# A change to a kernel

A Trainium2 kernel in raw Bass. Each change is traced through the code before it is run; then its result is given, and at the end why.

## The inputs

From the reference program:

~~~python
D_MODEL = 1024
BATCH = 1
SEQ = 512
DEPTH = 2
N_MEM = 256
EPS = 1e-6
HEAD_DIM = 128
RET_HEADS = D_MODEL // (2 * HEAD_DIM)
RET_DK = HEAD_DIM
RET_DV = HEAD_DIM
RET_CHUNK = 128
ROPE_BASE = 10000.0
HG_HEADS = D_MODEL // (2 * HEAD_DIM)
HG_DK = HEAD_DIM
HG_DV = HEAD_DIM
HG_CHUNK = 64
F_FLOOR = 1e-6
DSA_HEADS = D_MODEL // HEAD_DIM
DSA_HD = HEAD_DIM
DSA_BRANCHES = ((128, 1), (512, 4), (2048, 16))
DSA_BLOCK = 128
REL_BUCKETS = 32
REL_MAX_DIST = 2048
XA_HEADS = 4
XA_HD = D_MODEL // XA_HEADS
D_FF = ((8 * D_MODEL // 3 + 127) // 128) * 128
CONV_W = 3
N_EVEN = (DEPTH + 1) // 2
N_ODD = DEPTH // 2
EV_SIZES = (RET_HEADS * RET_DK, RET_HEADS * RET_DK, RET_HEADS * RET_DV, RET_HEADS * RET_DV,
            HG_HEADS * HG_DK, HG_HEADS * HG_DK, HG_HEADS * HG_DV, HG_HEADS * HG_DV)
EV_IN = sum(EV_SIZES)
EV_OUT = RET_HEADS * RET_DV + HG_HEADS * HG_DV
OD_IN = 3 * DSA_HEADS * DSA_HD
OD_OUT = DSA_HEADS * DSA_HD
HEAD_DIM_2 = 64
D_ATTN = D_MODEL // 2
def setup_inputs(seed=0):
    out = dict(first_inputs(seed))
    for name, value in second_inputs(seed + 1).items():
        if name != "x":
            out[name + "_2"] = value
    return out
def setup_inputs(seed=0):
    import zlib
    import numpy as np
    out = dict(_drawn_inputs(seed))
    spreads = {}
    factors = {'ev_ret_norm_g': 3.48,
     'ev_hg_norm_g': 3.3,
     'od_q_norm_g': 8.0,
     'od_k_norm_g': 8.0,
     'xa_norm_g': 8.0,
     'xa_mem_norm_g': 6.813,
     'xa_q_norm_g': 8.0,
     'xa_k_norm_g': 8.0,
     'ffn_conv_b': 4.454,
     'q_norm_g_2': 21.444,
     'k_norm_g_2': 8.0,
     'norm_ffn_g_2': 3.242,
     'pool_scale_2': 3.101}
    for name, (base, spread) in spreads.items():
        noise = np.random.default_rng([zlib.crc32(name.encode()), seed]).standard_normal(out[name].shape)
        drawn = base * np.exp(spread * noise) if base else spread * noise
        out[name] = jnp.asarray(drawn.astype(out[name].dtype))
    for name, factor in factors.items():
        out[name] = (out[name] * factor).astype(out[name].dtype)
    return out
~~~

## The kernel

This version passes the check below. Parts that the changes do not touch are left out, as marked.

~~~python
import contextlib
import math
import numpy as np
import concourse.bass as bass
from concourse import mybir
F32 = mybir.dt.float32
F32R = mybir.dt.float32r
I32 = mybir.dt.int32
ALU = mybir.AluOpType
ACT = mybir.ActivationFunctionType
AX = mybir.AxisListType
P = 128
S = 512
M = 256
D = 1024
KT = D // P
ST = S // P
# ... lines 18 to 21 left out
UNIT = 2048
# ... lines 23 to 42 left out
HG_CHUNK = 64
E_W = 640
CHAIN_2, CHAIN_P = 111, 12
def tables():
    t = np.arange(S, dtype=np.float32)
    half = P // 2
# ... lines 49 to 58 left out
    for half_block in (4, 8, 16, 32, 64):
        two = 2 * half_block
# ... lines 61 to 91 left out
def wait(eng, sem, v):
    if not isinstance(v, int) or v > 0:
        eng.wait_ge(sem, v)
class Counts:
    def __init__(self, eng, chain_sem=None):
        self.eng, self.sem = eng, chain_sem
# ... lines 98 to 104 left out
        self.nrm = Pos()
# ... lines 106 to 117 left out
    def link(self, ins):
        ins.then_inc(self.sem, 1)
        self.chain.off += 1
        self.eng.wait_ge(self.sem, self.chain.v)
    @contextlib.contextmanager
    def repeat(self, n, **per):
        before = {k: (pos.base, pos.off) for k, pos in self.all.items()}
# ... lines 125 to 134 left out
def program(nc, a, out, scratch):
    ctx = contextlib.ExitStack()
    with ctx:
        WS_T = 44
        base = (nc.sbuf_base + 31) // 32 * 32
        ws = ctx.enter_context(nc.sbuf_tensor("ws", [P, WS_T, S], F32))
# ... lines 141 to 144 left out
        def sem(name):
            return ctx.enter_context(nc.semaphore(name))
# ... lines 147 to 149 left out
        raw = sb("raw", [P, 2, UNIT])
# ... lines 151 to 180 left out
        psS = ctx.enter_context(nc.psum_tensor("psS", [P, 2, S], F32))
        psT = ctx.enter_context(nc.psum_tensor("psT", [P, 2, S], F32))
        st = psS[:, 0, 0:64]
        QR, KR, V0, RG, SD, GQ, KEY, CUM, GI, GG, DEC, RST = 0, 4, 8, 12, 16, 19, 23, 27, 31, 35, 39, 43
        ROT = 16
        OS, XC, OS2 = QR, KR, KEY
        ZA, ZB, DD, SX2, SX1, RO = 0, 4, 8, 12, 16, 39
        MEMT, MH, ML, KX, MV, XQ, XP, XPT = 0, 4, 8, 12, 16, 20, 28, 32
        XOL, XOH = 0, 36
        OQ, OK, OV, OE, OP, OPT = 0, 8, 16, 24, 32, 36
# ... lines 191 to 196 stand in the diff
        hsx1 = flat(SX1, 2).rearrange("p (h m c) -> p h m c", h=4, m=2)
        memt = flat(MEMT, 4).rearrange("p (k c) -> p k c", c=M)
        kx = flat(KX, 4).rearrange("p (k c) -> p k c", c=M)
        mH = wsr[:, MH:MH + 4, :].rearrange("p a b -> p (a b)").rearrange("p (k c) -> p k c", c=M)
        mL = wsr[:, ML:ML + 4, :].rearrange("p a b -> p (a b)").rearrange("p (k c) -> p k c", c=M)
        xv = flat(MV, 4).rearrange("p (t c) -> p t c", c=D)
        xpt = flat(XPT, 4).rearrange("p (h k q) -> p h k q", h=2, k=2)
        ov = flat(OV, 8).rearrange("p (t c) -> p t c", c=D)
        opt = flat(OPT, 8).rearrange("p (h k q) -> p h k q", h=2, k=4)
        fpt = flat(FPT, 8).rearrange("p (h k q) -> p h k q", h=2, k=4)
# ... lines 207 to 212 left out
        raw_in = [sem("raw_in0"), sem("raw_in1")]
        wh_ready, wl_ready = sem("wh_ready"), sem("wl_ready")
        job_done, job_free, piece_done = sem("job_done"), sem("job_free"), sem("piece_done")
        act_read = sem("act_read")
        sq_ready, sq_used = sem("sq_ready"), sem("sq_used")
        ms_ready, rs_ready = sem("ms_ready"), sem("rs_ready")
        diag_ready, rb_ready = sem("diag_ready"), sem("rb_ready")
        sum_ready, rh_ready, rl_ready = sem("sum_ready"), sem("rh_ready"), sem("rl_ready")
        taps_ready, prod_ready, f_raw = sem("taps_ready"), sem("prod_ready"), sem("f_raw")
        tn_ready, nh_ready, nl_ready = sem("tn_ready"), sem("nh_ready"), sem("nl_ready")
        s_done, mx_ready, p_exp, p_ready = sem("s_done"), sem("mx_ready"), sem("p_exp"), sem("p_ready")
        t_done, pt_ready = sem("t_done"), sem("pt_ready")
        x_in, par_in, table_in = sem("x_in"), sem("par_in"), sem("table_in")
        mem_in, e_in, pinv_in = sem("mem_in"), sem("e_in"), sem("pinv_in")
        consts = sem("consts")
        dve_chain, act_chain, pool_chain = sem("dve_chain"), sem("act_chain"), sem("pool_chain")
        kv_ready, keys_ready = sem("kv_ready"), sem("keys_ready")
        out_done = sem("out_done")
# ... lines 231 to 237 stand in the diff
        bias_sub, bias_exp, bias_sum, bias_ln, bias_row, bias_out = (
            sem("bias_sub"), sem("bias_exp"), sem("bias_sum"), sem("bias_ln"),
            sem("bias_row"), sem("bias_out"))
        lb_sub, lb_exp = sem("lb_sub"), sem("lb_exp")
        act_y, act_g, ffn_h, ffn_ready = sem("act_y"), sem("act_g"), sem("ffn_h"), sem("ffn_ready")
        pd_ready, pdh_ready, pdl_ready = sem("pd_ready"), sem("pdh_ready"), sem("pdl_ready")
        cv_ready, cvh_ready, cvl_ready = sem("cv_ready"), sem("cvh_ready"), sem("cvl_ready")
        mg_ready, mgh_ready, mgl_ready = sem("mg_ready"), sem("mgh_ready"), sem("mgl_ready")
        JOBS_ALL = sum(JOBS_1) + 2 * JOBS_2
        def col1(l, name, i, n=1):
            o = P1[name][0] + i
            return par1[:, l, o:o + n]
# ... lines 250 to 252 left out
        def col2(name, i, n=1):
            o = P2[name][0] + i
            return pc[:, o:o + n]
        LAYER = dict(job=JOBS_2, unit=UNITS_2, sq=12, stat=4, bc=10, row=32, rw=16, sm=2, hd=FT // 2, piece=8,
                     lay=1, ar=14, mg=8, mh=4)
# ... lines 258 to 276 stand in the diff
            def take_unit():
                pe.wait_ge(wl_ready, c.unit.v + 1)
            def take_job():
                pe.wait_ge(job_free, c.job.v + 1)
            def end_job(mm):
# ... lines 282 to 304 left out
            def token_major(op, ntt=ST):
                take_unit()
                take_job()
                for tt in range(ntt):
                    for k in range(KT):
                        mm = passes(G[:, c.job.p * 2 + tt // 2, (tt % 2) * 256:(tt % 2) * 256 + 256],
                                    k * 256, k * 256 + 256, op, k, slice(tt * P, tt * P + P),
                                    k == 0, k == KT - 1, swap=True)
                end_job(mm)
                c.unit.off += 1
            def normed(k):
                pe.wait_ge(nl_ready, c.nrm.v + k + 1)
            def stats(kind, m, ntt=ST, npairs=4):
                if m == 0:
                    wait(pe, ms_ready, c.stat.v)
# ... lines 320 to 340 left out
            def total():
                pe.wait_ge(sum_ready, c.sm.v + 1)
                wait(pe, ms_ready, c.stat.v)
# ... lines 344 to 390 left out
            def attention(rows, nk, probs, score, pv, per_job, scores_read):
                pe.wait_ge(kv_ready, c.lay.v + 1)
                pe.wait_ge(ms_ready, c.stat.v)
                for s_ in range(rows + PV_LAG):
                    if s_ < rows:
                        wait(pe, scores_read, c.row.v + (s_ - 1))
                        score(s_).then_inc(s_done, 1)
                    r = s_ - LAG
                    if 0 <= r < rows:
                        pe.wait_ge(p_ready, c.row.v + (r + 1))
                        wait(pe, pt_ready, c.row.v + (r - 1))
# ... lines 402 to 415 left out
            h_op, m_op, a_op = (hH, hL), (mH, mL), (aH, aL)
# ... lines 417 to 431 left out
            pe.wait_ge(consts, 5)
# ... lines 433 to 447 left out
            for l in range(2):
                if l == 0:
# ... lines 450 to 457 left out
                    pe.wait_ge(job_free, c.job.v + 2)
                    for s_ in range(18):
                        if s_ < 16:
                            h, jb = s_ // 4, s_ % 4
                            wait(pe, rp_ready, s_ - 1)
# ... lines 463 to 474 left out
                    pe.wait_ge(job_free, c.job.v + 2)
                    for h in range(4):
                        wait(pe, xc_ready, h - 1)
                        pe.matmul(psS[:, h % 2, :], ones[:], ws[:, OS + h, :], start=True, stop=True)\
                            .then_inc(mean_done, 1)
                    pe.wait_ge(xc_ready, 4)
                    for m in range(2):
                        stats("tile", m, npairs=2)
# ... lines 483 to 488 stand in the diff
                        zq = ZB if lev == 0 else zk
                        for h in range(4):
                            n = lev * 4 + h
                            wait(pe, hm_ready, n - 1)
                            if lev == 0:
                                pe.wait_ge(ms_ready, c.stat.v)
                            k_, q_ = ws[:, zk + h, :], ws[:, zq + h, :]
                            if lev < 6:
                                parts = [(ct * P, ct * P, ct * P, P) for ct in range(4)]
                            elif lev == 6:
                                parts = [(m * P, 256 * m, 256 * m + P, P) for m in range(2)]
                            else:
                                parts = [(m * 256, m * P, 256, 256) for m in range(2)]
                            for o, ks, qs, w in parts:
# ... lines 503 to 511 stand in the diff
                        if h % 2 == 0:
                            take_job()
                        o = G[:, c.job.p * 2 + h % 2, :]
                        v = lambda tt: ws[:, GI + tt, h * P:h * P + P]
# ... lines 516 to 530 left out
                    residual(h_op, mem=True, operand=normed)
                    c.nrm.off += 8
                else:
# ... lines 534 to 555 left out
                    pe.wait_ge(job_free, c.job.v + 2)
                    residual(h_op, mem=True)
                pe.wait_ge(nl_ready, c.nrm.v + 8)
# ... lines 559 to 587 left out
                pe.wait_ge(job_free, c.job.v + 2)
                residual(xo_op, late=True)
                ffn()
            with c.repeat(2, **LAYER):
# ... lines 592 to 604 left out
                pe.wait_ge(job_free, c.job.v + 1)
# ... lines 606 to 664 left out
        def _(act):
            c = Counts(act, act_chain)
            activation = nc.scalar.activation
            def split(done=job_done, count=None):
                g = c.unit
                act.wait_ge(raw_in[g.p], (g.base + (g.off - g.p)) * 8 + 16)
                if count is not None:
                    act.wait_ge(done, count)
                activation(wH[:, g.p, :], raw[:, g.p, :], ACT.Copy).then_inc(wh_ready, 1)
                g.off += 1
            def step(read=None, unit=True):
                act.wait_ge(job_done, c.job.v + 1)
                g = G[:, c.job.p * 2:c.job.p * 2 + 2, :]
                if read:
                    read(g)
                c.job.off += 1
                if unit:
                    split(job_done, c.job.v)
            def square(src, w=S):
                wait(act, sq_used, c.sq.v - 1)
                activation(sq[:, c.sq.p, :, 0:w], src, ACT.Square).then_inc(sq_ready, 1)
                c.sq.off += 1
            def store(dst, func):
                def read(g):
                    activation(dst, g, func).then_inc(act_read, 1)
                    c.ar.off += 1
                return read
            def heads(oH, w=S, src=None):
                for k in range(len(oH)):
                    act.wait_ge(tn_ready, c.nrm.v + 1)
                    activation(oH[k], src(k) if src else tn[:, k % 2, 0:w], ACT.Copy).then_inc(nh_ready, 1)
                    c.nrm.off += 1
            h_tiles = [hH[:, k, :] for k in range(KT)]
            def residual(pieces=False, mem=None, gain=None):
# ... lines 699 to 703 left out
                for jj in range(4):
# ... lines 705 to 710 left out
                    act.wait_ge(job_free, c.job.v + 2)
# ... lines 712 to 750 left out
            def ffn(l, gain):
                def pair_step(i):
                    act.wait_ge(job_free, c.job.v + 3)
                    if l is not None:
                        for t in range(2):
                            ins = activation(sq[:, 0, t, :], tn[:, t, :], ACT.Identity,
                                             bias=par1[:, l, bass.ds(i * 2 + (P1["cb"][0] + t), 1)],
                                             scale=par1[:, l, bass.ds(i * 2 + (P1["cw"][0] + 2 * FT + t), 1)])
                        ins.then_inc(act_y, 1)
                    else:
                        activation(sq[:, 0], tn[:], ACT.Silu).then_inc(act_g, 1)
# ... lines 762 to 771 left out
                with c.repeat(FT // 2, job=2, unit=2, hd=1) as i:
                    pair_step(i)
                act.wait_ge(ffn_ready, c.hd.v + 1)
                residual(pieces=True, gain=gain)
            act.dma_start(rb33[0:32, :], a["rel_bias"]).then_inc(b33_in, 16)
# ... lines 777 to 788 stand in the diff
                act.wait_ge(lb_sub, 1)
                activation(lbt[:, 0:12], lbt[:, 0:12], ACT.Exp).then_inc(lb_exp, 1)
                act.wait_ge(bias_sum, 1)
                activation(bs, bs, ACT.Ln).then_inc(bias_ln, 1)
                act.wait_ge(bias_row, 1)
                act.dma_start(scratch.rearrange("h (p w) -> h p w", w=E_W + 1)[:, :, 0:E_W],
                              bs.unsqueeze(1).to_broadcast([8, P, E_W])).then_inc(bias_out, 16)
            for l in range(2):
                if l == 0:
                    for j in range(12):
                        if j in (6, 7):
                            step(store(ws[:, RG + 2 * (j - 6):RG + 2 * (j - 6) + 2, :], ACT.Silu))
                        elif j in (10, 11):
                            step(store(ws[:, CUM + 2 * (j - 10):CUM + 2 * (j - 10) + 2, :], ACT.Sigmoid))
# ... lines 803 to 806 left out
                        elif j == 3:
                            bias_exps()
                        elif j == 8:
                            act.wait_ge(bias_out, 16)
                    act.wait_ge(ln_in, 1)
                    activation(flat(CUM, 4), flat(CUM, 4), ACT.Ln).then_inc(ln_ready, 1)
# ... lines 813 to 815 left out
                        square(ws[:, XC + 2 * m:XC + 2 * m + 2, :])
                    step()
                    for lev in range(8):
                        z = flat(ZA if lev % 2 == 0 else ZB, 4)
                        act.wait_ge(he_in, lev + 1)
# ... lines 821 to 832 stand in the diff
                        act.wait_ge(job_free, c.job.v + 2)
                        square(ws[:, OS2 + 2 * m:OS2 + 2 * m + 2, :])
                    heads(h_tiles[4:8])
                else:
                    act.wait_ge(bias_out, 16)
# ... lines 838 to 845 left out
                    probs = lambda r: ws[:, OP + r % 4, 0:(r % ST + 1) * P]
                    attention(32, None, probs, lambda r: exp_plain(r, probs(r)),
                              copy_rows(opt, lambda r: r % ST + 1), lambda m: hH[:, 2 * m:2 * m + 2, :], 2)
                residual(mem=l)
                heads(h_tiles)
# ... lines 851 to 862 left out
            with c.repeat(2, chain=2, **LAYER):
# ... lines 864 to 883 left out
                def gates():
                    for jj in range(4):
                        def read(_):
                            act.wait_ge(job_free, c.job.v + 3)
# ... lines 888 to 907 left out
        def _(dve):
# ... lines 909 to 916 left out
            def step(read=None, unit=True, act_too=False):
                dve.wait_ge(job_done, c.job.v + 1)
                if act_too:
                    dve.wait_ge(act_read, c.ar.v + 1)
                    c.ar.off += 1
                g = G[:, c.job.p * 2:c.job.p * 2 + 2, :]
                if read:
                    read(g)
                else:
                    dve.wait_ge(job_free, c.job.v + 2)
                    V.memset(tick[:], 0.0).then_inc(job_free, 1)
                c.job.off += 1
                if unit:
                    split()
            def store(dst, form=lambda g: g, mul=None):
                def read(g):
                    if mul is None:
                        V.tensor_copy(dst, form(g)).then_inc(job_free, 1)
                    else:
                        V.tensor_scalar(dst, form(g), mul, None, ALU.mult).then_inc(job_free, 1)
                return read
# ... lines 938 to 943 left out
            def rstd(pairs, cols, count):
                c.sq.off += pairs
                dve.wait_ge(sq_used, c.sq.v)
                V.tensor_scalar(ms[:, 0:cols], st[:, 0:cols], 1.0 / count, EPS, ALU.mult, ALU.add).then_inc(ms_ready, 1)
                c.stat.off += 1
                dve.wait_ge(rs_ready, c.stat.v)
            def fold(m):
                a_, b_ = (c.sq.off + m) % 2, (c.sq.off + m + 1) % 2
                if m:
# ... lines 953 to 955 left out
                    V.tensor_tensor(sq[:, a_], sq[:, a_], sq[:, b_], ALU.add).then_inc(sq_used, 1)
                if m == 3:
                    dve.wait_ge(sq_used, c.sq.v + 3)
                    V.tensor_tensor(sq[:, a_, 0, :], sq[:, a_, 0, :], sq[:, a_, 1, :], ALU.add).then_inc(sum_ready, 1)
# ... lines 960 to 964 left out
            def rstd_raw(pairs, dst, dup, count):
# ... lines 966 to 971 left out
                V.tensor_scalar(ms[:, 0:32], ms[:, 0:32], 1.0 / count, EPS, ALU.mult, ALU.add).then_inc(ms_ready, 1)
# ... lines 973 to 978 left out
            def tokens(dst, dup):
                def read(g):
                    for tt in range(ST):
                        ins = V.tensor_scalar(dst[:, tt, :], quarters(g)[:, tt, :], rbc[:, tt * dup:tt * dup + 1],
# ... lines 983 to 985 left out
            def scaled(dst):
                def read(g):
                    V.tensor_tensor(dst, g, rb_pair, ALU.mult).then_inc(job_free, 1)
                return read
            def diagonal(cols):
                wait(dve, rb_ready, c.bc.v - 1)
                for tt, col in enumerate(cols):
                    ins = V.tensor_scalar(diag[:, c.bc.p, tt * P:tt * P + P], ident[:], rsb[:, col:col + 1], None, ALU.mult)
                ins.then_inc(diag_ready, 1)
                c.bc.off += 1
            def norm(src, gain, w=S):
                dve.wait_ge(rb_ready, c.bc.v)
                bank = (c.bc.off - 1) % 2
                for k in range(KT):
                    wait(dve, nl_ready, c.nrm.v - 1)
                    V.scalar_tensor_tensor(tn[:, k % 2, 0:w], src(k), gain(k), psT[:, bank, 0:w], ALU.mult, ALU.mult)\
                        .then_inc(tn_ready, 1)
                    c.nrm.off += 1
            def norm_x(gain):
                rstd(4, ST, D)
                diagonal(range(ST))
                norm(lambda k: x[:, k, :], gain)
            def residual(pieces=False, mem=None, gain=None):
                for jj in range(4):
# ... lines 1010 to 1012 left out
                    def add(g):
                        V.tensor_tensor(x[:, 2 * jj:2 * jj + 2, :], x[:, 2 * jj:2 * jj + 2, :], g, ALU.add)\
                            .then_inc(job_free, 1)
                    step(add, unit=False)
                    if gain:
                        for k in (2 * jj, 2 * jj + 1):
                            dve.wait_ge(rh_ready, c.rw.v + 1)
                            V.scalar_tensor_tensor(hL[:, k, :], x[:, k, :], gain(k), hH[:, k, :].bitcast(F32),
                                                   ALU.mult, ALU.subtract).then_inc(rl_ready, 1)
# ... lines 1022 to 1031 left out
            def attention(rows, probs, row, out_h, out_l, per_job):
                n_out = 0
                def out():
                    nonlocal n_out
                    def tail(g):
                        V.tensor_tensor(out_l(n_out), g, out_h(n_out).bitcast(F32), ALU.subtract).then_inc(job_free, 1)
# ... lines 1038 to 1056 left out
            def ffn(l, gain, before=None):
                def pair_step(i):
                    step(scaled(tn[:]), unit=False)
                    if l is not None:
                        dve.wait_ge(act_y, c.hd.v + 1)
                        for tap, lag in ((1, 1), (0, 2)):
                            for t in range(2):
                                w = par1[:, l, bass.ds(i * 2 + (P1["cw"][0] + tap * FT + t), 1)]
                                ins = V.scalar_tensor_tensor(sq[:, 0, t, lag:S], tn[:, t, 0:S - lag], w,
# ... lines 1066 to 1068 left out
                        ins.then_inc(taps_ready, 1)
# ... lines 1070 to 1073 left out
                    dve.wait_ge(job_free, c.job.v + 2)
# ... lines 1075 to 1080 left out
                dve.wait_ge(job_free, c.job.v + 2)
# ... lines 1082 to 1092 left out
            dve.sem_inc(job_free, 2)
# ... lines 1094 to 1097 left out
            V.memset(halves[0:64, 0:1], 1.0).then_inc(consts, 1)
            V.memset(halves[64:P, 1:2], 1.0).then_inc(consts, 1)
            def bias_rows():
                def whole(g):
                    V.tensor_copy(bb[:, 0:2, 0:S], g[0:8]).then_inc(job_free, 1)
                def rest(g):
                    V.tensor_copy(bb[:, 2, 0:S], g[0:8, 0, :])
                    V.tensor_copy(bb[:, :, S:E_W], g[0:8, 1, 0:3 * P].rearrange("p (b w) -> p b w", b=3))\
                        .then_inc(job_free, 1)
                step(whole, unit=False)
                step(rest, unit=False)
                dve.wait_ge(job_free, c.job.v + 2)
                c.link(V.tensor_tensor(bm, bb[:, 0, :], bb[:, 1, :], ALU.max))
                c.link(V.tensor_tensor(bm, bm, bb[:, 2, :], ALU.max))
                V.tensor_tensor(bb, bb, bm.unsqueeze(1).to_broadcast([8, 3, E_W]), ALU.subtract).then_inc(bias_sub, 1)
            m4, lb, oml = lbt[:, 12:16], lbt[:, 16:20], lbt[:, 20:24]
            def bounds():
                c.link(V.tensor_tensor(m4, colx("lb", 0, 4), colx("lb", 4, 4), ALU.max))
                c.link(V.tensor_tensor(m4, m4, colx("lb", 8, 4), ALU.max))
                V.tensor_tensor(lbt[:, 0:12].rearrange("p (r h) -> p r h", r=3),
                                colx("lb", 0, 12).rearrange("p (r h) -> p r h", r=3),
                                m4.unsqueeze(1).to_broadcast([P, 3, 4]), ALU.subtract).then_inc(lb_sub, 1)
                V.tensor_scalar(gqk[:, 0:1], colx("oq", 0), colx("ok", 0), P ** -0.5, ALU.mult, ALU.mult)
                for l in range(2):
                    for t in range(2):
                        V.tensor_scalar(gqk[:, 1 + 2 * l + t:2 + 2 * l + t], col1(l, "xq", t), col1(l, "xk", t),
                                        256 ** -0.5, ALU.mult, ALU.mult)
            def bias_sums():
                dve.wait_ge(bias_exp, 1)
                c.link(V.tensor_tensor(bs, bb[:, 0, :], bb[:, 1, :], ALU.add))
                V.tensor_tensor(bs, bs, bb[:, 2, :], ALU.add).then_inc(bias_sum, 1)
                dve.wait_ge(lb_exp, 1)
                c.link(V.tensor_tensor(m4, lbt[:, 0:4], lbt[:, 4:8], ALU.add))
                c.link(V.tensor_tensor(m4, m4, lbt[:, 8:12], ALU.add))
                c.link(V.reciprocal(m4, m4))
                c.link(V.tensor_tensor(lb, lbt[:, 0:4], m4, ALU.mult))
# ... lines 1134 to 1147 stand in the diff
                    dve.wait_ge(nl_ready, c.nrm.v)
                    def rotary(dst):
                        def read(g):
                            p0, p1 = slice(0, 64), slice(64, P)
                            V.tensor_tensor(dst, g, rot_c.unsqueeze(1).to_broadcast([P, 2, S]), ALU.mult)
                            V.tensor_tensor(tn[p0], g[p1], rot_s[p1].unsqueeze(1).to_broadcast([64, 2, S]), ALU.mult)
                            ins = V.tensor_tensor(tn[p1], g[p0], rot_s[p0].unsqueeze(1).to_broadcast([64, 2, S]), ALU.mult)
                            ins.then_inc(job_free, 1)
                            dve.wait_ge(job_free, c.job.v + 3)
                            c.link(V.tensor_tensor(dst, dst, tn[:], ALU.add))
                        return read
                    def forget(jj):
                        def read(g):
                            f2, k2 = ws[:, CUM + 2 * jj:CUM + 2 * jj + 2, :], ws[:, KEY + 2 * jj:KEY + 2 * jj + 2, :]
                            for t in range(2):
                                h = 2 * jj + t
                                ins = V.tensor_scalar(f2[:, t, :], f2[:, t, :], oml[:, h:h + 1], lb[:, h:h + 1],
                                                      ALU.mult, ALU.add)
                            ins.then_inc(job_free, 1)
                            dve.wait_ge(job_free, c.job.v + 3)
                            c.link(V.tensor_scalar(k2, f2, -1.0, 1.0, ALU.mult, ALU.add))
# ... lines 1169 to 1189 left out
                    dve.wait_ge(job_free, c.job.v + 2)
                    V.memset(tick[:], 0.0).then_inc(ln_in, 1)
                    n_out = 0
                    for s_ in range(17):
# ... lines 1194 to 1199 left out
                        if s_ in (11, 16):
                            step(store(ws[:, OS + 2 * n_out:OS + 2 * n_out + 2, :]), unit=False)
                            n_out += 1
                    for h in range(4):
                        dve.wait_ge(mean_done, h + 1)
                        V.scalar_tensor_tensor(ws[:, XC + h, :], psS[:, h % 2, :], -1.0 / P, ws[:, OS + h, :],
                                               ALU.mult, ALU.add).then_inc(xc_ready, 1)
                    def head_norm(src, gain, gate, to=None):
                        rstd(2, 16, P)
                        first = c.bc.off
                        diagonal(range(4))
                        for h in range(4):
                            if h < 3:
                                diagonal(range(4 * h + 4, 4 * h + 8))
                            dve.wait_ge(rb_ready, c.bc.v - (1 if h < 3 else 0))
                            o = ws[:, src + h, :]
                            c.link(V.scalar_tensor_tensor(o, o, gain(h), psT[:, (first + h) % 2, :], ALU.mult, ALU.mult))
                            if to is None:
                                wait(dve, nl_ready, c.nrm.v - 1)
# ... lines 1219 to 1235 stand in the diff
                            dve.wait_ge(hs_done, n + 1)
                            b = psS[:, n % 2, :].rearrange("p (k q) -> p k q", q=P)
                            d = ws[:, DD + h, :].rearrange("p (k q) -> p k q", q=P)
                            if lev == 0:
                                ins = V.tensor_tensor(d, b, hmask[:, 0:1, :].to_broadcast([P, 4, P]), ALU.mult)
                            elif lev < 6:
                                ins = V.copy_predicated(d, hmask[:, lev:lev + 1, :].bitcast(I32).to_broadcast([P, 4, P]), b)
                            elif lev == 6:
                                ins = V.tensor_copy(hsx1[:, h], b[:, 0:2, :])
                            else:
                                ins = V.tensor_copy(ws[:, SX2 + h, :], psS[:, n % 2, :])
                            ins.then_inc(hm_ready, 1)
                    for lev in range(8):
                        if lev == 1:
# ... lines 1250 to 1288 stand in the diff
                    head_norm(OS2, lambda h: colx("hg", h), GG)
                else:
                    rstd(4, ST, D)
                    by_token(1)
                    for j in range(12):
                        if j < 4:
                            step(squared(j, store(ws[:, OK + 2 * j:OK + 2 * j + 2, :])))
                        elif j < 8:
                            if j == 4:
                                rstd_raw(4, rsb, 1, P)
                                first = c.bc.off
                                diagonal(range(4))
                                diagonal(range(4, 8))
                            step(squared(j - 4, store(ws[:, OQ + 2 * (j - 4):OQ + 2 * (j - 4) + 2, :], mul=gqk[:, 0:1])))
                        else:
                            step(tokens(ov[:, :, (j - 8) * 256:(j - 8) * 256 + 256], 1))
                        if 5 <= j <= 8:
                            dve.wait_ge(rb_ready, c.bc.v)
                            for h in (2 * j - 10, 2 * j - 9):
                                ins = V.tensor_tensor(ws[:, OK + h, :], ws[:, OK + h, :], psT[:, (first + h) % 2, :], ALU.mult)
                            if j < 8:
                                for h in (2 * j - 8, 2 * j - 7):
                                    diagonal(range(4 * h, 4 * h + 4))
                            else:
                                ins.then_inc(keys_ready, 1)
                                rstd_raw(4, rsq, 1, P)
                    dve.wait_ge(keys_ready, 1)
                    dve.wait_ge(job_free, c.job.v + 2)
# ... lines 1317 to 1336 left out
                for j in range(4):
                    if j < 3:
                        diagonal((2 * j + 2, 2 * j + 3))
                    def queries(g):
                        for t in range(2):
                            ins = V.tensor_scalar(ws[:, XQ + 2 * j + t, :], g[:, t, :],
                                                  gqk[:, 1 + 2 * l + t:2 + 2 * l + t], None, ALU.mult)
                        ins.then_inc(job_free, 1)
                    step(squared(j, queries))
                    dve.wait_ge(rb_ready, c.bc.v - (1 if j < 3 else 0))
                    ins = V.tensor_tensor(kx[:, 2 * j:2 * j + 2, :], kx[:, 2 * j:2 * j + 2, :],
                                          psT[:, (first + j) % 2, 0:M].unsqueeze(1).to_broadcast([P, 2, M]), ALU.mult)
                ins.then_inc(kv_ready, 1)
# ... lines 1350 to 1362 left out
            with c.repeat(2, chain=CHAIN_2, **LAYER) as l:
# ... lines 1364 to 1367 left out
                for j in range(10):
# ... lines 1369 to 1384 left out
                    if 5 <= j <= 8:
                        dve.wait_ge(rb_ready, c.bc.v)
                        ins = V.tensor_tensor(ws[:, FK + j - 5, :], ws[:, FK + j - 5, :], psT[:, j % 2, :], ALU.mult)
# ... lines 1388 to 1390 left out
                        else:
                            ins.then_inc(keys_ready, 1)
# ... lines 1393 to 1398 left out
                V.tensor_tensor_scan(ws[0:8, CDEC, :], ones[0:8, 0:1].to_broadcast([8, S]), ft(3), 0.0,
                                     ALU.mult, ALU.add).then_inc(c_ready, 1)
                for m in range(4):
                    step(store(ws[:, FNC + 2 * m:FNC + 2 * m + 2, :], mul=-1.0), unit=False)
                dve.wait_ge(job_free, c.job.v + 2)
# ... lines 1404 to 1417 left out
                for jj in range(4):
                    def pools(g):
                        for t in range(2):
                            ins = V.tensor_scalar(ws[:, MG + 2 * jj + t, :], g[:, t, :], col2("ps", 2 * jj + t), None, ALU.mult)
                        ins.then_inc(job_free, 1)
# ... lines 1423 to 1425 left out
                for tap, lag in ((2, 0), (1, 1), (0, 2)):
                    for t in range(2):
                        w = col2("cw", tap * 2 + t)
                        if lag == 0:
                            ins = V.tensor_scalar(y[:, t, :], z[:, t, :], w, None, ALU.mult)
                        else:
                            ins = V.scalar_tensor_tensor(y[:, t, lag:S], z[:, t, 0:S - lag], w, y[:, t, lag:S],
# ... lines 1433 to 1439 left out
                for jj in gates():
                    dve.wait_ge(act_read, c.ar.v + 1)
                    c.ar.off += 1
                    dve.wait_ge(job_free, c.job.v + 2)
# ... lines 1444 to 1450 left out
                def branch(unit):
                    for jj in range(4):
                        def gated(g):
# ... lines 1454 to 1456 left out
                            V.tensor_tensor(sq[:, c.mg.p], ws[:, GATE + 2 * jj:GATE + 2 * jj + 2, :], g, ALU.mult)\
                                .then_inc(job_free, 1)
# ... lines 1459 to 1469 left out
        def _(pool):
            c = Counts(pool, pool_chain)
            W = nc.gpsimd
            W.memset(ident[:], 0.0).then_inc(pool_chain, 1)
            c.chain.off += 1
            W.memset(ones[:], 1.0).then_inc(consts, 1)
            W.memset(neghalf[:], -0.5).then_inc(consts, 1)
            pool.wait_ge(pool_chain, 1)
            W.affine_select(out=ident[:], in_=ident[:], compare_op=ALU.not_equal, fill=1.0, base=0,
                            pattern=[[-1, P]], channel_multiplier=1).then_inc(consts, 1)
            pool.wait_ge(consts, 5)
            def rstd(dst, cols):
                pool.wait_ge(ms_ready, c.stat.v + 1)
                W.tensor_tensor(dst[:, 0:cols], ms[:, 0:cols], neghalf[:].to_broadcast([P, cols]), ALU.pow)\
                    .then_inc(rs_ready, 1)
                c.stat.off += 1
            def tails(oH, oL, w=S, src=None):
                for k in range(len(oH)):
                    pool.wait_ge(nh_ready, c.nrm.v + 1)
                    W.tensor_tensor(oL[k], src(k) if src else tn[:, k % 2, 0:w], oH[k].bitcast(F32), ALU.subtract).then_inc(nl_ready, 1)
                    c.nrm.off += 1
            h_h, h_l = [hH[:, k, :] for k in range(KT)], [hL[:, k, :] for k in range(KT)]
            m_h, m_l = [mH[:, k, :] for k in range(KT)], [mL[:, k, :] for k in range(KT)]
            def norm(hs=h_h, ls=h_l, w=S):
                rstd(rsb, w // P)
                tails(hs, ls, w)
            def ffn():
                with c.repeat(FT // 2, hd=1) as i:
                    pool.wait_ge(ffn_h, c.hd.v + 1)
# ... lines 1499 to 1510 stand in the diff
                else:
                    rstd(rsb, 32)
                    rstd(rsq, 32)
                norm(m_h, m_l, M)
                norm()
                rstd(rsb, 8)
                rstd(rsq, 16)
                rstd(rsb, ST)
                ffn()
                if l == 0:
                    rstd(rsb, ST)
# ... lines 1522 to 1524 left out
            with c.repeat(2, chain=CHAIN_P, job=JOBS_2, stat=4, hd=FT // 2, lay=1, mg=8, mh=4):
                rstd(rsb, ST)
                rstd(rsb, 32)
                rstd(rsq, 32)
                pool.wait_ge(job_free, c.job.v + 12)
# ... lines 1530 to 1542 left out
                W.tensor_tensor(pb[64:P], pb[64:P], u[64:P], ALU.subtract).then_inc(pd_ready, 1)
# ... lines 1544 to 1550 left out
                def merge(last):
                    for jj in range(4):
                        pool.wait_ge(job_free, c.job.v + 3)
                        o = ws[:, MG + 2 * jj:MG + 2 * jj + 2, :]
                        W.tensor_tensor(o, o, sq[:, c.mg.p], ALU.add).then_inc(mg_ready, 1)
                        c.mg.off += 1
                        c.job.off += 1
                        if last:
                            pool.wait_ge(mgh_ready, c.mh.v + 1)
                            W.tensor_tensor(wsr[:, MGL + 2 * jj:MGL + 2 * jj + 2, :], o,
                                            wsr[:, MGH + 2 * jj:MGH + 2 * jj + 2, :].bitcast(F32), ALU.subtract).then_inc(mgl_ready, 1)
# ... lines 1562 to 1579 left out
def _in_units(w):
    half = w.shape[1] // 2
    return [u for c in range(0, half, 256) for u in (_unit(w, 0, KT, c, c + 256), _unit(w, 0, KT, half + c, half + c + 256))]
def kernel(**inputs):
# ... lines 1584 to 1586 left out
    units = []
# ... lines 1588 to 1632 left out
~~~

## The check

Each version is built for the chip and then run in the instruction-level simulator with its race detector on. The run must end, and the outputs must be finite and agree with the reference within bounds. A version can fail by a data race, a semaphore race, a deadlock, NaN or inf, wrong values, a read of memory that it has not written, or a refusal by the build. The simulator fills memory that was never written with NaN and refuses most reads of bytes that still belong to an earlier tile. The race detector takes semaphore waits and drains, with what follows from them, as order. Queue order serves between TensorE's matmuls and transposes, except in the row-tile case below; on another engine it does not order a compute instruction's write after an earlier compute instruction's read, whatever the distance. It also counts as data races, when nothing orders them, two engines on one PSUM bank and 32-partition quadrant, reads included; two matmuls from different row tiles of one tiling mode into one bank and quadrant; and two Pool instructions in which different Q7 cores both read or both write the same 16 partitions, the cores being counted from each operand's start partition. A wait on an engine's compute instruction covers its earlier compute instructions. Most reads of SBUF or PSUM bytes last written under another tensor's name are refused, padding included.

## Change 1, to the kernel above

~~~diff
--- before.py
+++ after.py
@@ -191,6 +191,9 @@
         FQ, FK, FV, FP, CDEC, FNC, FPT, CX, CB, CC, PX_, PINV, PL = 0, 4, 8, 12, 42, 16, 24, 32, 34, 36, 38, 40, 42
         MG, GATE, MGH, MGL = 8, 16, 24, 32
         rb_pair = rbt.unsqueeze(1).to_broadcast([P, 2, S])
+        def blocks(t, half):
+            v = t.rearrange("p (n two l) -> p n two l", two=2, l=half)
+            return v[:, :, 0, :], v[:, :, 1, :]
         def flat(t, n):
             return ws[:, t:t + n, :].rearrange("p a b -> p (a b)")
         rot_c, rot_s = ws[:, ROT, :], ws[:, ROT + 1, :]
@@ -231,7 +234,7 @@
         rs_done, rp_ready = sem("rs_done"), sem("rp_ready")
         mean_done, xc_ready = sem("mean_done"), sem("xc_ready")
         f_done, f_act, c_ready = sem("f_done"), sem("f_act"), sem("c_ready")
-        ln_in, ln_ready = sem("ln_in"), sem("ln_ready")
+        ln_in, ln_ready, scan_ready = sem("ln_in"), sem("ln_ready"), sem("scan_ready")
         he_in, he_exp, hz_ready, hs_done, hm_ready = (sem("he_in"), sem("he_exp"), sem("hz_ready"),
                                                       sem("hs_done"), sem("hm_ready"))
         b33_in, b33_mask = sem("b33_in"), sem("b33_mask")
@@ -258,19 +261,21 @@
         block = ctx.enter_context(nc.Block())
         @block.sync
         def _(sp):
-            sp.dma_start(x[:], a["x"]).then_inc(x_in, 16)
+            for m in range(4):
+                sp.dma_start(x[:, 2 * m:2 * m + 2, :], a["x"][:, 2 * m:2 * m + 2, :]).then_inc(x_in, 16)
+            sp.dma_start(raw[:, 0, :], a["units"][0]).then_inc(raw_in[0], 16)
             for dst, s_ in ((par1[:], a["par1"]), (parx[:], a["parx"]), (par2[:], a["par2"]), (fb[:], a["fb"]),
                             (causal[:], a["causal"]), (hmask[:], a["hg_masks"])):
                 sp.dma_start(dst, s_).then_inc(par_in, 16)
-            for j in range(2):
-                sp.dma_start(raw[:, j, :], a["units"][j]).then_inc(raw_in[j], 16)
+            sp.dma_start(raw[:, 1, :], a["units"][1]).then_inc(raw_in[1], 16)
             with sp.Fori(1, (N_UNITS + 2) // 2) as i:
                 for j in range(2):
                     sp.wait_ge(wl_ready, i * 2 + (j - 1))
                     sp.dma_start(raw[:, j, :], a["units"][i * 2 + j]).then_inc(raw_in[j], 16)
-            sp.wait_ge(job_free, JOBS_ALL + 2)
-            sp.dma_start(out, x[:]).then_inc(out_done, 16)
-            sp.wait_ge(out_done, 16)
+            for m in range(4):
+                sp.wait_ge(job_free, JOBS_ALL - 1 + m)
+                sp.dma_start(out[:, 2 * m:2 * m + 2, :], x[:, 2 * m:2 * m + 2, :]).then_inc(out_done, 16)
+            sp.wait_ge(out_done, 64)
         @block.tensor
         def _(pe):
             c = Counts(pe)
@@ -483,6 +488,7 @@
                     token_major(h_op)
                     for h in range(4):
                         spread()
+                    token_major(h_op)
                     for lev in range(8):
                         pe.wait_ge(hz_ready, lev + 1)
                         zk = ZA if lev % 2 == 0 else ZB
@@ -503,9 +509,7 @@
                                 mm = pe.matmul(psS[:, n % 2, o:o + w], k_[:, ks:ks + P], q_[:, qs:qs + w],
                                                start=True, stop=True)
                             mm.then_inc(hs_done, 1)
-                        if lev == 0:
-                            token_major(h_op)
-                        elif lev in (2, 4):
+                        if lev in (1, 3):
                             plain(h_op)
                     pe.wait_ge(hm_ready, 32)
                     for h in range(4):
@@ -777,12 +781,12 @@
             act.dma_start(oh33, a["onehot"].rearrange("k (b w) -> k b w", b=3)).then_inc(b33_in, 16)
             act.dma_start(ws[:, ROT:ROT + 2, :], a["rotary"].rearrange("p (a b) -> p a b", b=S)).then_inc(table_in, 16)
             act.dma_start(ws[:, DEC:DEC + 5, :], a["decay"].rearrange("p (a b) -> p a b", b=S)).then_inc(table_in, 16)
-            act.wait_ge(x_in, 16)
             for m in range(4):
+                act.wait_ge(x_in, 16 * (m + 1))
                 square(x[:, 2 * m:2 * m + 2, :])
             split()
+            heads(h_tiles)
             split()
-            heads(h_tiles)
             def bias_exps():
                 act.wait_ge(bias_sub, 1)
                 activation(bb, bb, ACT.Exp).then_inc(bias_exp, 1)
@@ -821,12 +825,16 @@
                         if lev == 0:
                             activation(flat(ZA, 4), flat(ZB, 4), ACT.Exp, scale=-1.0)
                             activation(flat(ZB, 4), flat(ZB, 4), ACT.Exp).then_inc(he_exp, 1)
+                            step()
+                        elif 2 ** (lev + 1) < HG_CHUNK:
+                            activation(z, z, ACT.Exp).then_inc(he_exp, 1)
                         else:
-                            activation(z, z, ACT.Exp).then_inc(he_exp, 1)
-                        if lev == 2:
-                            step()
-                        elif lev in (4, 6):
-                            step(store(ws[:, GG + lev - 4:GG + lev - 2, :], ACT.Silu))
+                            half = 2 ** (lev + 1)
+                            z0, z1 = blocks(z, half)
+                            activation(z0, z0, ACT.Exp)
+                            activation(z1, blocks(flat(CUM, 4), half)[1], ACT.Exp).then_inc(he_exp, 1)
+                        if lev in (3, 5):
+                            step(store(ws[:, GG + lev - 3:GG + lev - 1, :], ACT.Silu))
                     heads(h_tiles[0:4], src=lambda k: ws[:, RO + k, :])
                     for m in range(2):
                         c.job.off += 1
@@ -1134,14 +1142,16 @@
                 c.link(V.tensor_scalar(oml, lb, -1.0, 1.0, ALU.mult, ALU.add))
                 dve.wait_ge(bias_ln, 1)
                 V.tensor_tensor(bs, bs, bm, ALU.add).then_inc(bias_row, 1)
-            dve.wait_ge(x_in, 16)
-            dve.wait_ge(consts, 5)
-            dve.wait_ge(par_in, 96)
             for m in range(4):
                 fold(m)
+            dve.wait_ge(consts, 5)
+            rstd(4, ST, D)
+            diagonal(range(ST))
             split()
+            dve.wait_ge(x_in, 64)
+            dve.wait_ge(par_in, 96)
+            norm(lambda k: x[:, k, :], lambda k: col1(0, "mix", k))
             split()
-            norm_x(lambda k: col1(0, "mix", k))
             for l in range(2):
                 if l == 0:
                     dve.wait_ge(table_in, 32)
@@ -1219,17 +1229,15 @@
                             V.tensor_tensor(tn[:, h % 2, :] if to is None else ws[:, to + h, :], o,
                                             ws[:, gate + h, :], ALU.mult).then_inc(tn_ready, 1)
                             c.nrm.off += 1
+                    dve.wait_ge(ln_ready, 1)
+                    for h in range(4):
+                        ins = V.tensor_tensor_scan(ws[:, CUM + h, :], ws[:, RST, :], ws[:, CUM + h, :], 0.0,
+                                                   ALU.mult, ALU.add)
+                    ins.then_inc(scan_ready, 1)
                     head_norm(XC, lambda h: colx("ret", h), RG, RO)
                     inputs = lambda n: store(ws[:, GI:GI + 4, n * 256:n * 256 + 256], quarters)
                     step(inputs(0))
-                    dve.wait_ge(ln_ready, 1)
-                    for h in range(4):
-                        c.link(V.tensor_tensor_scan(ws[:, CUM + h, :], ws[:, RST, :], ws[:, CUM + h, :], 0.0,
-                                                    ALU.mult, ALU.add))
-                    cum, gq, key = flat(CUM, 4), flat(GQ, 4), flat(KEY, 4)
-                    def blocks(t, half):
-                        v = t.rearrange("p (n two l) -> p n two l", two=2, l=half)
-                        return v[:, :, 0, :], v[:, :, 1, :]
+                    gq, key = flat(GQ, 4), flat(KEY, 4)
                     def mask(lev):
                         for h in range(4):
                             n = lev * 4 + h
@@ -1250,39 +1258,21 @@
                             mask(0)
                         half = 2 ** (lev + 1)
                         z = flat(ZA if lev % 2 == 0 else ZB, 4)
-                        n_, w_ = 2048 // (2 * half) if lev else 512, half if lev else 4
-                        wait(dve, hs_done, 4 * max(lev - 1, 1) if lev else 0)
-                        if lev == 0:
-                            v = cum.rearrange("p (n l) -> p n l", l=4)
-                            ins = V.tensor_tensor(flat(ZB, 4).rearrange("p (n l) -> p n l", l=4), v,
-                                                  v[:, :, 0:1].to_broadcast([P, 512, 4]), ALU.subtract)
-                        else:
-                            c0, c1 = blocks(cum, half)
-                            z0, z1 = blocks(z, half)
-                            end = c0[:, :, half - 1:half].to_broadcast([P, n_, w_])
-                            V.tensor_tensor(z0, end, c0, ALU.subtract)
-                            if half < HG_CHUNK:
-                                ins = V.tensor_tensor(z1, c1, end, ALU.subtract)
-                            else:
-                                ins = V.tensor_copy(z1, c1)
-                        ins.then_inc(he_in, 1)
-                        if half >= HG_CHUNK and lev < 7:
-                            dve.wait_ge(he_in, lev + 1)
-                            c.link(V.tensor_tensor(c1, c1, end, ALU.add))
                         if lev >= 2:
                             mask(lev - 1)
-                        if lev == 2:
-                            step(inputs(1))
-                        elif lev in (4, 6):
+                        if lev in (3, 5):
                             step(None, act_too=True)
                         dve.wait_ge(he_exp, lev + 1)
                         if lev == 0:
                             V.tensor_tensor(flat(ZA, 4), flat(ZA, 4), key, ALU.mult)
                             ins = V.tensor_tensor(flat(ZB, 4), flat(ZB, 4), gq, ALU.mult)
                         else:
+                            z0, z1 = blocks(z, half)
                             V.tensor_tensor(z0, z0, blocks(key, half)[0], ALU.mult)
                             ins = V.tensor_tensor(z1, z1, blocks(gq, half)[1], ALU.mult)
                         ins.then_inc(hz_ready, 1)
+                        if lev == 0:
+                            step(inputs(1))
                     mask(7)
                     for m in range(2):
                         step(store(ws[:, OS2 + 2 * m:OS2 + 2 * m + 2, :]), unit=False)
@@ -1499,12 +1489,37 @@
                     W.tensor_tensor(aL[:, bass.ds(i * 2, 2), :], sq[:, 1], aH[:, bass.ds(i * 2, 2), :].bitcast(F32),
                                     ALU.subtract).then_inc(ffn_ready, 1)
                     c.hd.off += 1
+            def level_sums():
+                cum = flat(CUM, 4)
+                pool.wait_ge(tn_ready, c.nrm.v + 4)
+                pool.wait_ge(scan_ready, 1)
+                for lev in range(8):
+                    half = 2 ** (lev + 1)
+                    z = flat(ZA if lev % 2 == 0 else ZB, 4)
+                    if lev == 0:
+                        v = cum.rearrange("p (n l) -> p n l", l=4)
+                        W.tensor_tensor(flat(ZB, 4).rearrange("p (n l) -> p n l", l=4), v,
+                                        v[:, :, 0:1].to_broadcast([P, 512, 4]), ALU.subtract).then_inc(he_in, 1)
+                        continue
+                    pool.wait_ge(hs_done, 4 * max(lev - 1, 1))
+                    c0, c1 = blocks(cum, half)
+                    z0, z1 = blocks(z, half)
+                    end = c0[:, :, half - 1:half].to_broadcast([P, 2048 // (2 * half), half])
+                    if half < HG_CHUNK:
+                        W.tensor_tensor(z0, end, c0, ALU.subtract)
+                        W.tensor_tensor(z1, c1, end, ALU.subtract).then_inc(he_in, 1)
+                    else:
+                        W.tensor_tensor(z0, end, c0, ALU.subtract).then_inc(he_in, 1)
+                        if lev < 7:
+                            pool.wait_ge(he_exp, lev + 1)
+                            c.link(W.tensor_tensor(c1, c1, end, ALU.add))
             norm()
             for l in range(2):
                 if l == 0:
                     for m in range(2):
                         rstd(rsb, 16)
                         if m == 0:
+                            level_sums()
                             tails(h_h[0:4], h_l[0:4], src=lambda k: ws[:, RO + k, :])
                         else:
                             tails(h_h[4:8], h_l[4:8])
~~~

### Trace

1. The hunks in order.
 - `blocks` moves to the top of `program`.
 - New semaphore `scan_ready`.
 - SP: the load of `x` becomes four DMAs, all on `x_in`; raw unit 0 is issued before the parameters; the store of `out` becomes four DMAs behind `job_free` at JOBS_ALL-1+m.
 - PE: the second `token_major` goes before the level loop; the `plain` jobs come after levels 1 and 3.
 - ACT: waits on `x_in` in steps of 16; `heads` goes between the two splits; levels 5 to 7 take the exponential of half of CUM directly; steps fall at levels 0, 3 and 5.
 - DVE: start reordered; scans before `head_norm`; level differences removed; `step(inputs(1))` after level 0.
 - Pool: `level_sums` writes ZA, ZB and CUM and increments `he_in`.

2. Store of `out`. `dve.sem_inc(job_free, 2)` gives a start of 2, so JOBS_ALL-1 means JOBS_ALL-3 jobs are finished: the first of the last four, which is the final residual's jj=0. For m=3 the value is JOBS_ALL+2, the old one. Each `add` writes `x[:, 2*jj:2*jj+2, :]` and carries the increment, so DMA m reads finished tiles. `out_done` is waited only at 64, the sum of all four. This closes.

3. Load of `x`. SP issues, with no wait between them, `sp.dma_start(x[:, 2 * m:2 * m + 2, :], ...).then_inc(x_in, 16)` for m=0..3. ACT does `act.wait_ge(x_in, 16 * (m + 1))` and then `square(x[:, 2 * m:2 * m + 2, :])`. Does 16 mean that DMA 0 has landed? The final value is 64, and all four DMAs can be in flight while ACT waits for 16. The Trainium skill, on DMA, says that a DMA's 16 is made of separate increments from up to 16 engines that finish independently, and that with two DMAs in flight on one semaphore a threshold can be filled by the later one's early completions. It asks for one semaphore per in-flight slot.

4. A trip by hand: 128 partitions give k=16. Suppose engines 0 to 14 have finished DMA 0 (15 increments), and engine 0 has also finished DMA 1 (1 more). `x_in` is 16, and engine 15's eight partitions of `x[:, 0:2, :]` have not landed. ACT passes and squares them. The same holds at 32 and 48; only 64 is unambiguous. Could the shared SP queue order them? The skill says completion is not FIFO per issuing engine, and that DMAs through one engine are ordered only by the completion semaphore. Could something else hold back DMA 1? SP has no wait before the `Fori`, and nothing else gates the four. The waits at 16, 32 and 48 can therefore be met by different increments.

5. Other multi-DMA semaphores, for contrast. `par_in` is waited at 96, the total of six; `table_in` at 32, the total of two. In the loop shown, each further `raw_in[j]` DMA is issued only after a `wl_ready` wait on the slot's earlier unit. DVE's new `dve.wait_ge(x_in, 64)` is a total and sound. The intermediate waits are peculiar to the new ACT line.

6. Start order on DVE and ACT. DVE: fold ×4, consts 5, `rstd`, `diagonal`, split, norm, split. ACT: square ×4, split, heads, split. DVE's first split needs ACT's first `wh_ready`, which comes before `heads`; `heads` needs `tn_ready` from DVE's norm, which follows that split. `ident` is covered by consts 5, and `par1` by `par_in` 96. There is no cycle.

7. Jobs of the level loop. Let `inputs(0)` be job n. PE's second `token_major` is n+1 and needs `job_free` n+2, so jobs up to n-1 are finished. `plain` after level 1 is n+2 and needs job n; `plain` after level 3 is n+3 and needs job n+1. DVE runs `inputs(1)` after `hz_ready` 1, and PE issues that job before level 0, so DVE reaches `mask(0)`, which PE awaits at n=2 of level 0 through `hm_ready`. ACT steps at 0, 3 and 5 match DVE's job order. GG slices at lev 3 and 5 are 0:2 and 2:4. ACT's `he_exp` precedes its step, so `act_read` does not wait on DVE's level. This closes.

8. Pool before DVE's old reads: ZB is XC's space (4..7). `pool.wait_ge(tn_ready, c.nrm.v + 4)` is 12, after `head_norm`'s four products into RO, so XC is no longer read. ZA is OS's space; ACT writes it only after `he_in` 1. ACT's squares of XC come earlier in the chain, before the statistics that `rstd` needs. CUM is complete by `scan_ready`: the increment sits on the last of four independent scans, and it covers earlier DVE instructions.

9. Reuse of ZA and ZB. Level 1 (ZB) and level 2 (ZA) wait for `hs_done` 4, level 3 for 8, level 7 for 24: each covers the last PE level that used that buffer. At level 5 ACT writes `z1` only after `he_in` 6, which follows Pool's `hs_done` 16 wait. This closes.

10. CUM update. At lev 5 Pool waits `he_exp` 6 before `c1 += end`. ACT's increment is on the instruction that reads `c1`, and ACT had waited `he_in` 6, which covers Pool's earlier reads of `c1`. `c.link` waits for completion before level 6. At lev 6 the value is 7, by the same path; level 7 skips the update. Values: at lev 5 chunk-local sums feed `z1`, as the removed copy did, then the sums are extended. The numbers agree with the old ones.

11. Operands and counts. Pool's operands are all SBUF, start at partition 0 and match in shape: at lev 1, `end` is [P, 512, 4]; at lev 7, [P, 4, 256]. So each Q7 core keeps its partitions. Two Pool links are added and six DVE links removed before the later `repeat`; CHAIN_2 and CHAIN_P state increments inside the repeated body, where no link changed.

12. Weighing. The level rework closes at each access. The one fault is `act.wait_ge(x_in, 16 * (m + 1))` against four unordered DMAs on one semaphore. It is met at the first instructions of the run, independent of later code. The data may also be read early, but the ambiguous wait is the cause and is present on every schedule. The forecast is a semaphore race on `x_in`. The remaining doubt is whether the simulator treats one queue's completions as ordered.

Verdict before the run: it fails with a semaphore race (chance of passing: 15 in 100).

### Result

The version failed with a semaphore race.

~~~text
SemaphoreRace: Activation (I-10052) waits for semaphore $129 x_in >= 16, which can be met by SP (I-53) (incremented it to 16) and also by SP (I-56) (incremented it to 64): on hardware the wait may pass after either.
~~~

## Trying a fix

Steps 3 and 4 already find this fault: the wait in the message is `act.wait_ge(x_in, 16 * (m + 1))` at m=0, I-53 is likely the first x DMA (16) and I-56 the fourth (64). A semaphore of its own for each DMA keeps the early squares.

~~~diff
--- before.py
+++ after.py
@@ -226,5 +226,6 @@
         s_done, mx_ready, p_exp, p_ready = sem("s_done"), sem("mx_ready"), sem("p_exp"), sem("p_ready")
         t_done, pt_ready = sem("t_done"), sem("pt_ready")
-        x_in, par_in, table_in = sem("x_in"), sem("par_in"), sem("table_in")
+        x_in = [sem("x_in0"), sem("x_in1"), sem("x_in2"), sem("x_in3")]
+        par_in, table_in = sem("par_in"), sem("table_in")
         mem_in, e_in, pinv_in = sem("mem_in"), sem("e_in"), sem("pinv_in")
         consts = sem("consts")
@@ -263,5 +264,5 @@
         def _(sp):
             for m in range(4):
-                sp.dma_start(x[:, 2 * m:2 * m + 2, :], a["x"][:, 2 * m:2 * m + 2, :]).then_inc(x_in, 16)
+                sp.dma_start(x[:, 2 * m:2 * m + 2, :], a["x"][:, 2 * m:2 * m + 2, :]).then_inc(x_in[m], 16)
             sp.dma_start(raw[:, 0, :], a["units"][0]).then_inc(raw_in[0], 16)
             for dst, s_ in ((par1[:], a["par1"]), (parx[:], a["parx"]), (par2[:], a["par2"]), (fb[:], a["fb"]),
@@ -783,5 +784,5 @@
             act.dma_start(ws[:, DEC:DEC + 5, :], a["decay"].rearrange("p (a b) -> p a b", b=S)).then_inc(table_in, 16)
             for m in range(4):
-                act.wait_ge(x_in, 16 * (m + 1))
+                act.wait_ge(x_in[m], 16)
                 square(x[:, 2 * m:2 * m + 2, :])
             split()
@@ -1149,5 +1150,6 @@
             diagonal(range(ST))
             split()
-            dve.wait_ge(x_in, 64)
+            for m in range(4):
+                dve.wait_ge(x_in[m], 16)
             dve.wait_ge(par_in, 96)
             norm(lambda k: x[:, k, :], lambda k: col1(0, "mix", k))
~~~

Each `x_in[m]` gets one DMA and every wait asks for its full 16, so no other DMA can meet it. DVE waits for all four before `norm` reads x. `out_done` and `par_in` are waited only at their totals and stay. Three more semaphores are allocated, and a left-out line that names `x_in` would break the build. The first message may also have hidden a fault in the level rework, though its waits close on a recount. Chance of passing: 80 in 100.

The patched version passed the check.

The pass confirms separate semaphores on `x_in`, though the patched version was not run on a chip. The patch cures the fault and adds no more order than needed: ACT still squares each piece on its own, and DVE still waits for all four. It gives up only three further semaphores. The level rework passed as part of the whole, and no run tested its hunks alone. No other printed wait shows the same slip.

## Why change 1 failed

When a wait counts the increment of a DMA in flight, an increment that it does not count is safe only when it is ordered after that wait, or after the increments that the wait counted. The later loads of `x` had neither order. That a DMA's engines finish independently is from the Trainium skill's DMA page. Before the change one DMA loaded `x`, and the wait was for its whole 16.

A chip could be harmed: ACT could square bytes that have not landed.

The trace in hindsight. Steps 3 and 4 decided it, and step 5's contrast with the waits at a total holds. Step 11 is false in one shape: "at lev 1, `end` is [P, 512, 4]". With `half` 4, 2048 // (2 * 4) is 256, so it is [P, 256, 4]; the operands still match. Step 6's claim about DVE's first split rested on left-out lines. The patched version keeps the level rework, so its pass supports, for this check, the job order, the ZA, ZB and CUM reuse and the chain counts of steps 6 to 11. The failing run's message settles step 12's doubt for this wait: the checker does not treat the increments of these DMAs on `x_in` as ordered by their one queue.

To carry over. When several DMAs in flight together increment one semaphore, check every wait below their total: only the full sum is unambiguous. A consumer that starts piece by piece needs one semaphore per piece, or each later DMA must be issued only after the earlier one's full count, or after the wait that does not count the later DMA.
